# A change to a kernel

A Trainium2 kernel in raw Bass. Each change is traced through the code before it is run; then its result is given, and at the end why.

## The inputs

From the reference program:

~~~python
D_MODEL = 1024
BATCH = 1
SEQ = 512
DEPTH = 2
HEAD_DIM = 64
N_HEADS = D_MODEL // HEAD_DIM
ATTN_DIM = N_HEADS * HEAD_DIM
D_FF = 256 * ((8 * D_MODEL // 3 + 255) // 256)
ROPE_THETA = 10000.0
RMS_EPS = 1e-6
N_A_LAYERS = DEPTH // 2
N_B_LAYERS = DEPTH - N_A_LAYERS
MOBA_BLOCK = 256
MOBA_TOPK = 3
MOBA_Q_CHUNK = 16
DILATED_BRANCHES = ((128, 1), (512, 4), (2048, 16))
N_BRANCHES = len(DILATED_BRANCHES)
N_SUBLAYERS = 3
kernel_name = "yoco_moba_longnet_macaron_adaln"
_drawn_inputs = setup_inputs
def setup_inputs(seed: int = 0) -> dict:
    key = jax.random.key(seed)
    ks = jax.random.split(key, 17)
    D, F = D_MODEL, D_FF
    def w(k, shape, fan_in, gain=1.0):
        return jax.random.normal(k, shape, jnp.float32) * (gain * fan_in ** -0.5)
    def norm_gain(k, shape):
        return 1.0 + 0.05 * jax.random.normal(k, shape, jnp.float32)
    return {
        "x": jax.random.normal(ks[0], (BATCH, SEQ, D), jnp.float32),
        "c": jax.random.normal(ks[1], (BATCH, D), jnp.float32),
        "ada_w": w(ks[2], (DEPTH, D, N_SUBLAYERS * 3 * D), D, 0.5),
        "ada_b": 0.02 * jax.random.normal(ks[3], (DEPTH, N_SUBLAYERS * 3 * D), jnp.float32),
        "norm_g": norm_gain(ks[4], (DEPTH, N_SUBLAYERS, D)),
        "ffn_w_gate": w(ks[5], (DEPTH, 2, D, F), D),
        "ffn_w_up": w(ks[6], (DEPTH, 2, D, F), D),
        "ffn_w_down": w(ks[7], (DEPTH, 2, F, D), F),
        "moba_w_qkv": w(ks[8], (N_A_LAYERS, D, 3 * ATTN_DIM), D),
        "moba_w_o": w(ks[9], (N_A_LAYERS, ATTN_DIM, D), ATTN_DIM),
        "kv_ada_w": w(ks[10], (D, 2 * D), D, 0.5),
        "kv_ada_b": 0.02 * jax.random.normal(ks[11], (2 * D,), jnp.float32),
        "kv_norm_g": norm_gain(ks[12], (D,)),
        "kv_w": w(ks[13], (D, N_BRANCHES * 2 * ATTN_DIM), D),
        "dil_w_q": w(ks[14], (N_B_LAYERS, D, N_BRANCHES * ATTN_DIM), D),
        "dil_w_o": w(ks[15], (N_B_LAYERS, ATTN_DIM, D), ATTN_DIM),
        "final_g": norm_gain(ks[16], (D,)),
    }
def setup_inputs(seed=0):
    import zlib
    import numpy as np
    out = dict(_drawn_inputs(seed))
    spreads = {}
    factors = {'ada_b': 2.789, 'norm_g': 3.48, 'kv_ada_b': 8.0, 'kv_norm_g': 8.0}
    for name, (base, spread) in spreads.items():
        noise = np.random.default_rng([zlib.crc32(name.encode()), seed]).standard_normal(out[name].shape)
        drawn = base * np.exp(spread * noise) if base else spread * noise
        out[name] = __import__('jax').numpy.asarray(drawn.astype(out[name].dtype))
    for name, factor in factors.items():
        out[name] = (out[name] * factor).astype(out[name].dtype)
    return out
~~~

## The kernel

This version passes the check below. Parts that the changes do not touch are left out, as marked.

~~~python
from contextlib import ExitStack
import numpy as np
import concourse.bass as bass
from concourse import mybir
F32 = mybir.dt.float32
F32R = mybir.dt.float32r
BF16 = mybir.dt.bfloat16
ALU = mybir.AluOpType
ACT = mybir.ActivationFunctionType
P = 128
D = 1024
S = 512
F = 2816
HEADS = 16
HD = 64
# ... lines 16 to 18 left out
TT = S // P
G = HEADS // 4
HALF = HD // 2
NB = 3
UNIT = 1024
PAIR = 256
# ... lines 25 to 45 left out
FIRST_COLS = 2 * P
# ... lines 47 to 60 left out
STEPS, EARLY, PRE = 16, 4, 6
# ... lines 62 to 67 left out
READ_OUT = {"mixA": {1: ((0, 0),), 2: ((0, 1),), 7: ((1, 0),), 8: ((1, 1),), 15: ((2, 0), (2, 1))},
# ... lines 69 to 72 left out
OUT_K = 6
OUT_N = OUT_K * P
# ... lines 75 to 85 left out
TAIL_BANK = {"woA": (0, 1, 2, 3, 4, 6, 5, 0), "woB": (0, 1, 2, 4, 5, 6, 7, 0)}
# ... lines 87 to 89 left out
def build(nc, x_t, c_col, ada_first, ada, ada_bias, gains, gate_up, down, mixa_w, kv_w, mixb_w, cos_t, sin_t,
          mask_a, mask_b, ident_in, out):
    with ExitStack() as ctx:
        def sem(name):
            return ctx.enter_context(nc.semaphore(name))
        def sb(stack, name, shape, dt=F32):
            return stack.enter_context(nc.sbuf_tensor(name, shape, dt))
# ... lines 97 to 104 left out
        ident = sb(ctx, "ident", [P, P])
# ... lines 106 to 133 left out
        with ExitStack() as mixer_space:
            cos = sb(mixer_space, "cos", [P, S])
            sin = sb(mixer_space, "sin", [P, S])
            rotated = sb(mixer_space, "rotated", [P, 2, S])
            rot_st = sb(mixer_space, "rot_st", [P, 2, 2, S], F32R)
            v_out = sb(mixer_space, "v_out", [P, 4, TT, 2, HD], F32R)
            q_st = sb(mixer_space, "q_st", [P, 2, NB, S], F32R)
            k_hi = sb(mixer_space, "k_hi", [P, 2, NB, S], F32R)
# ... lines 142 to 149 stand in the diff
            m_b = sb(mixer_space, "m_b", [P, TT, 6 * P], BF16)
            negmax = sb(mixer_space, "negmax", [P, 2])
            denom = sb(mixer_space, "denom", [P, 4])
            rdenom = sb(mixer_space, "rdenom", [P, 2])
        ps = ctx.enter_context(nc.psum_tensor("ps", [P, 8, 512], F32))
        flat = ps[:].rearrange("p b n -> p (b n)")
        rb = ps[:, 4, :]
        stat = ps[:, 5, 0:TT]
        first_ps = [ps[:, (6, 7, 5)[k % 3], 0:2] for k in range(KT)]
        ada_ps = flat[:, 6 * 512:6 * 512 + ADA_W]
# ... lines 160 to 165 stand in the diff
            return nc.dram_tensor(name, shape, F32, kind="Internal").ap()
        dram_q = {"A": scratch("qa", (G, 1, 2, 2, P, S)), "B": scratch("qb", (G, NB, 2, 2, P, S))}
        dram_k = {"A": scratch("ka", (G, 1, 2, 2, P, S)), "B": scratch("kb", (G, NB, 2, 2, P, S))}
        dram_v = {"A": scratch("va", (G, 1, 4, P, TT * 2 * HD)), "B": scratch("vb", (G, NB, 4, P, TT * 2 * HD))}
        w_landed = [sem("w_landed0"), sem("w_landed1")]
        w_hi_done = sem("w_hi_done")
# ... lines 172 to 197 left out
        q_direct = sem("q_direct")
        q_landed, k_landed, v_landed = sem("q_landed"), sem("k_landed"), sem("v_landed")
        rot_hi_done, rot_lo_done = sem("rot_hi_done"), sem("rot_lo_done")
        v_hi_done = sem("v_hi_done")
        rb_kept_done = sem("rb_kept_done")
        s_done, negmax_done, exp_done = sem("s_done"), sem("negmax_done"), sem("exp_done")
# ... lines 204 to 209 stand in the diff
        h_read = sem("h_read")
        y_done, out_stored = sem("y_done"), sem("out_stored")
        carrier = sem("carrier")
        def classes(ap):
            return ap.rearrange("p (c l) -> p c l", c=4)
        def by_class(ap):
            return ap.rearrange("p (l c) -> p c l", c=4)
        def h_count(name):
            order = ("ffn0", "mixA", "woA", "ffn1", "kv", "ffn2", "mixB", "woB", "ffn3")
# ... lines 219 to 221 left out
        def groups(eng, is_a, group):
# ... lines 223 to 231 left out
        def w_split_hi(act, u, slot, n=UNIT, first=False):
# ... lines 233 to 235 left out
            nc.scalar.copy(w_hi[:, slot, 0:n], w_raw[:, slot, 0:n]).then_inc(w_hi_done, 1)
# ... lines 237 to 244 left out
        def pe_k_tile(bank, slot, k4, in_hi, in_lo, k, last_k):
            for j in range(2):
                cols = slice(k4 * PAIR + j * P, k4 * PAIR + (j + 1) * P)
                mm = three_passes(ps[:, bank + j, :], w_hi[:, slot, cols], w_lo[:, slot, cols],
                                  in_hi[:, k, :], in_lo[:, k, :], k == 0, k == last_k)
            return mm
        def pe_k_tile_v(bank, slot, k4, k, last_k, in_hi=h_hi, in_lo=h_lo):
            cols = slice(k4 * PAIR, (k4 + 1) * PAIR)
            for t in range(TT):
                o = ps[:, bank + t // 2, (t % 2) * PAIR:(t % 2 + 1) * PAIR]
                tokens = slice(t * P, (t + 1) * P)
                mm = three_passes(o, in_hi[:, k, tokens], in_lo[:, k, tokens],
# ... lines 257 to 264 left out
        def pe_first_stats(pe):
            pe.wait_ge(sq_taken, KT - 1)
            for t in range(TT):
                mm = nc.tensor.matmul(stat[:, t:t + 1], tmp[:, 2, t * P:(t + 1) * P], ones[:, 0:1],
                                      start=True, stop=True)
            mm.then_inc(stat_done, 1)
        def pe_first_col(pe, k):
            if k in FIRST_ON_PE:
                pe.wait_ge(first_landed[2 * k + 1], 16)
                for half in range(2):
                    for r in range(FIRST_ROWS):
                        cols = slice(r * FIRST_COLS + half * P, r * FIRST_COLS + (half + 1) * P)
# ... lines 277 to 280 left out
            for v in range(2 * k, 2 * k + (1 if k in FIRST_ON_PE else 2)):
                for half in range(2):
                    mm = nc.tensor.matmul(first_ps[k][:, half:half + 1],
                                          ada0[:, v, half * P:(half + 1) * P], ones[:, 0:1],
                                          start=k not in FIRST_ON_PE and v % 2 == 0 and half == 0, stop=True, skip_group_check=True)
            mm.then_inc(col_summed, 1)
            if k == KT - 1:
                pe.sem_inc(ada_summed, 2)
        def pe_first_pairs(pe):
            for k in range(KT):
# ... lines 291 to 296 left out
                for pair in range(2):
                    for half in range(2):
                        c = (2 * pair + k % 2) * PAIR + half * P
                        mm = three_passes(ps[:, 2 * pair + half, :], w_hi[:, j % 2, c:c + P],
                                          w_lo[:, j % 2, c:c + P], h_hi[:, k, :], h_lo[:, k, :],
                                          k == 0, k == KT - 1)
                    if k == KT - 1 and pair == 0:
                        mm.then_inc(first_pair, 1)
                if k % 2 == 1:
                    mm.then_inc(unit_used, 1)
                if k + 2 < KT:
                    pe_first_col(pe, k + 2)
        def pe_stats(pe, r, name=None):
# ... lines 310 to 315 left out
            for t in range(TT):
                mm = nc.tensor.matmul(stat[:, t:t + 1], tmp[:, 2, t * P:(t + 1) * P], ones[:, 0:1],
                                      start=True, stop=True)
            mm.then_inc(stat_done, 1)
# ... lines 320 to 326 left out
        def pe_ada_sum(pe, block):
            pe.wait_ge(ada_added, adds_before(block) + KT)
            pe.wait_ge(mod_ready, block)
            for n in range(KT):
                cols = slice(n * P, (n + 1) * P)
                mm = nc.tensor.transpose(ada_ps[:, cols], ada_acc[:, cols], ident[:])
            mm.then_inc(ada_summed, 1)
        def pe_pair(pe, u0, pair, bank, ks, in_hi, in_lo, k_ready=None, between=None):
            last_k, k = sum(ks) - 1, 0
            for j, kn in enumerate(ks):
# ... lines 337 to 339 left out
                for k4 in range(kn):
                    if k_ready is not None:
                        k_ready(pe, k)
                    mm = pe_k_tile(bank, j % 2, k4, in_hi, in_lo, k, last_k)
                    k += 1
                mm.then_inc(unit_used, 1)
# ... lines 346 to 389 left out
        def pe_out_part(pe, name, part):
            tile, ks = part
            if ks[0] == 0:
                out_unit_ready(pe, name, tile)
                if tile < 3:
                    pe.wait_ge(pair_free, PAIR0[name] + (1 if tile < (2 if name == "woA" else 1) else 2))
                else:
                    pe.wait_ge(part_added, (0 if name == "woA" else KT) + tile - 2)
            for k in ks:
                if tile == 0 and k < OUT_BY_POOL:
                    pe.wait_ge(out_in_low, (0 if name == "woA" else OUT_BY_POOL) + k + 1)
                elif tile == 0:
                    pe.wait_ge(h_lo_done, h_count(name) + k + 1)
                cols = slice(k * P, (k + 1) * P)
                mm = three_passes(ps[:, tile % 3, :], w_hi[:, tile % 2, cols], w_lo[:, tile % 2, cols],
                                  h_hi[:, k, :], h_lo[:, k, :], k == 0, k == OUT_K - 1)
            if ks[-1] == OUT_K - 1:
                mm.then_inc(unit_used, 1)
        def pe_out_tail(pe, name, tile, k):
            slot, c = tile // 4, (tile % 4 * 2 + k - OUT_K) * P
            if k == OUT_K:
                if tile % 4 == 0:
                    out_unit_ready(pe, name, 8 + slot)
                if tile == 0:
                    pe.wait_ge(h_lo_done, h_count(name) + OUT_K + 1)
                scored = G * STEPS * (1 if name == "woA" else 2)
                if tile < 3:
# ... lines 417 to 424 stand in the diff
                    pe.wait_ge(o_done, scored)
            elif tile == 0:
                pe.wait_ge(h_lo_done, h_count(name) + KT)
            mm = three_passes(ps[:, TAIL_BANK[name][tile], :], w_hi[:, slot, c:c + P], w_lo[:, slot, c:c + P],
                              h_hi[:, k, :], h_lo[:, k, :], k == OUT_K, k == KT - 1)
            if k == KT - 1:
                mm.then_inc(unit_used if tile % 4 == 3 else tile_done, 1)
        def pe_kv(pe):
# ... lines 433 to 436 left out
            with pe.Fori(0, G * NB // 2) as i:
                pe_pair(pe, i * 8 + u0, i * 4 + p0 - 2, 0, FULL_KS, kv_h_hi, kv_h_lo, h_ready)
                pe_pair(pe, i * 8 + u0 + 2, i * 4 + p0 - 1, 2, FULL_KS, kv_h_hi, kv_h_lo)
                for j in range(4):
# ... lines 441 to 444 left out
                    for k in (2 * j, 2 * j + 1):
                        cols = slice(k % 2 * 2 * PAIR, (k % 2 + 1) * 2 * PAIR)
                        for t in range(TT):
                            tokens = slice(t * P, (t + 1) * P)
                            mm = three_passes(ps[:, V_BANK + t, :], kv_h_hi[:, k, tokens], kv_h_lo[:, k, tokens],
                                              w_hi[:, j % 2, cols], w_lo[:, j % 2, cols], k == 0, k == KT - 1)
                    mm.then_inc(unit_used, 1)
        def pe_mixer(pe, name):
            layer = name[-1]
            is_a = layer == "A"
            nb = 1 if is_a else NB
            u0, p0, h0 = UNIT0[name], PAIR0[name], h_count(name)
            st0, hd0 = (0, 0) if is_a else (STEPS * G, HEADS)
            def tiles(s):
                return s % 4 + 1 if is_a else 6
            def substep(g, n):
# ... lines 461 to 464 left out
                if is_a:
# ... lines 466 to 470 left out
                    if pair == 2:
                        mm = pe_k_tile_v(bank, unit % 2, k % 4, k, KT - 1)
                    else:
                        mm = pe_k_tile(bank, unit % 2, k % 4, h_hi, h_lo, k, KT - 1)
                else:
                    if n % 4 == 0:
                        pe.wait_ge(pair_free, g * 3 + p0 + pair + (1 if unit in (0, 2, 4) else 2))
                    for j in range(2):
                        kt = 2 * (n % 4) + j
                        cols = slice(kt * P, (kt + 1) * P)
                        if n < 4:
                            pe.wait_ge(h_lo_done, h0 + kt + 1)
                        mm = three_passes(ps[:, unit % 3, :], w_hi[:, unit % 2, cols],
                                          w_lo[:, unit % 2, cols], h_hi[:, kt, :], h_lo[:, kt, :],
                                          kt == 0, kt == KT - 1)
                if n % 4 == 3:
                    mm.then_inc(unit_used, 1)
                elif n > 20 - 1 and not is_a and isinstance(g, int) and g == G - 1:
                    mm.then_inc(h_read, 1)
            def score(a, s):
                sl, i = (s // 4) % 2, s % 4
                if i == 0:
                    pe.wait_ge(k_landed, a * 512 + 128 * (hd0 + s // 4) + 128)
                    pe.wait_ge(q_landed, a * 256 + 64 * (hd0 + s // 4) + 64)
                    if s == 0 and not is_a:
                        pe.wait_ge(q_direct, a * 64 + 64)
                if s >= 1:
                    pe.wait_ge(negmax_done, a * STEPS + st0 + s)
                tile, past = slice(i * P, (i + 1) * P), slice(0, (i + 1) * P)
                if is_a:
                    qs = [q_st[:, sl, 0, tile]]
                    keys = [(k_hi[:, sl, 0, past], k_lo[:, sl, 0, past], scores[:, past])]
                else:
                    keys = [(k_hi[:, sl, 0, :], k_lo[:, sl, 0, :], scores[:, 0:4 * P])]
                    for b in (1, 2):
                        keys.append((k_hi[:, sl, b, tile], k_lo[:, sl, b, tile],
                                     scores[:, (3 + b) * P:(4 + b) * P]))
                    qs = [q_st[:, sl, b, tile] for b in range(NB)]
                for q, (kh, kl, o) in zip(qs, keys):
                    nc.tensor.matmul(o, q, kh, start=True, stop=False)
                    mm = nc.tensor.matmul(o, q, kl, start=False, stop=True)
                mm.then_inc(s_done, 1)
            def transpose_p(a, s):
                st = a * STEPS + st0 + s
                pe.wait_ge(exp_done, st + 1)
                if s >= 1:
                    pe.wait_ge(pt_lo_done, st)
                for n in range(tiles(s)):
                    mm = nc.tensor.transpose(pt_ps[:, n * P:(n + 1) * P], probs[:, s % 2, n * P:(n + 1) * P],
# ... lines 520 to 531 stand in the diff
                for n in range(tiles(s)):
# ... lines 533 to 543 stand in the diff
                                             o_rows[:, t, hp * P:(hp + 1) * P], ident[:])
                mm.then_inc(ot_done, 1)
            def group(g, a, following):
                if a is None:
                    for n in range(24):
                        substep(g, n)
# ... lines 550 to 552 left out
                wo = "wo" + layer
                def early(n):
                    if following is not None:
                        substep(following, n)
                    else:
                        pe_out_part(pe, wo, OUT_AHEAD[n])
# ... lines 559 to 564 left out
                for s in range(STEPS):
                    subs = steps.get(s, ()) if gemm else ()
                    score(a, s)
                    if s == (12 if is_a else 11):
                        transpose_o(a, 0)
                    if s == 15:
# ... lines 571 to 576 stand in the diff
                        substep(g, n)
# ... lines 578 to 591 stand in the diff
            wo, a = "wo" + layer, G - 1
            for s in range(STEPS):
                subs = OUT_SUBSTEPS.get(s, ())
                score(a, s)
                if s == (12 if is_a else 11):
                    transpose_o(a, 0)
                for part in subs[:1]:
# ... lines 599 to 604 stand in the diff
                    pe_out_part(pe, wo, part)
                if s == 15:
                    pe_out_tail(pe, wo, 2, OUT_K)
# ... lines 608 to 620 stand in the diff
            for k in (OUT_K, KT - 1):
                pe_out_tail(pe, wo, KT - 1, k)
        def ada_dma(sp, block, k, first=False):
            slot = k % ADA_SLOTS
            if not first:
                sp.wait_ge(ada_added, adds_before(block) + k - ADA_SLOTS + 1)
            sp.dma_start(ada_raw[:, slot, :], ada[block, k]).then_inc(ada_landed[slot], 16)
        def ada_add(dve, block, k):
# ... lines 629 to 636 left out
            else:
                dve.wait_ge(ada_added, adds_before(block) + k)
                nc.vector.scalar_tensor_tensor(out=ada_acc[:], in0=ada_raw[:, slot, :],
                                               scalar=c_act[:, k:k + 1], in1=ada_acc[:],
                                               op0=ALU.mult, op1=ALU.add).then_inc(ada_added, 1)
# ... lines 642 to 649 left out
        def first_add(dve, chunk, rows):
# ... lines 651 to 654 left out
            for r in rows:
                for v in FIRST_CHUNKS[chunk]:
# ... lines 657 to 659 left out
                    else:
                        dve.wait_ge(ada_added, n - 1)
                        nc.vector.scalar_tensor_tensor(out=acc, in0=ada0[:, v, r * FIRST_COLS:(r + 1) * FIRST_COLS],
                                                       scalar=c_act[:, row:row + 1], in1=acc,
                                                       op0=ALU.mult, op1=ALU.add).then_inc(ada_added, 1)
                    n += 1
        def first_mod(dve, k):
            dve.wait_ge(col_summed, k + 1)
            nc.vector.tensor_tensor(mod[:, 0, k:k + 1], first_ps[k][:, 0:1], mod_bias[:, 0, k:k + 1],
                                    ALU.add).then_inc(col_stored, 1)
# ... lines 670 to 673 left out
        def mod_store(dve, block):
            dve.wait_ge(ada_summed, block + 1)
            nc.vector.tensor_reduce(mod_sum[:], ada_ps.rearrange("p (n l) -> p n l", n=KT),
                                    mybir.AxisListType.X, ALU.add).then_inc(lanes_summed, 1)
            dve.wait_ge(lanes_summed, block - 1)
            at = slice(block, block + 1) if isinstance(block, int) else bass.ds(block, 1)
            nc.vector.tensor_tensor(mod[:, at, :], mod_sum[:].rearrange("p (o n) -> p o n", o=1),
                                    mod_bias[:, at, :], ALU.add).then_inc(mod_ready, 1)
# ... lines 682 to 720 left out
        def dve_first(dve):
# ... lines 722 to 728 left out
            def low(k):
                dve.wait_ge(h_hi_done, k + 1)
                nc.vector.scalar_tensor_tensor(out=h_lo[:, k, :], in0=tmp[:, 3 + k % 2, :],
                                               scalar=mod[:, 0, k:k + 1], in1=h_hi[:, k, :].bitcast(F32),
                                               op0=ALU.add, op1=ALU.subtract).then_inc(h_lo_done, 1)
            for n in range(1, KT):
# ... lines 735 to 737 left out
                nc.vector.tensor_tensor(tmp[:, 2, :], tmp[:, 0 if n == 1 else 2, :], tmp[:, SQ_SLOT[n % 4], :],
                                        ALU.add).then_inc(sq_taken, 1)
            w_split_lo(dve, 0, 0)
            dve.wait_ge(consts_in, 16 * 3)
            nc.vector.tensor_scalar(mod_sum[:], mod_bias[:, 1, :], 1.0, None, ALU.add).then_inc(col_stored, 1)
# ... lines 743 to 775 left out
        def act_first(act):
# ... lines 777 to 793 left out
            nc.scalar.activation(silu_g[:, 0, :], ps[:, 0, :], ACT.Silu).then_inc(silu_done, 1)
            act.wait_ge(unit_used, 4)
            nc.scalar.activation(silu_g[:, 1, :], ps[:, 2, :], ACT.Silu).then_inc(silu_done, 1)
            w_split_hi(act, 5, 1)
            for b in range(2):
                act.wait_ge(pair_free, b + 3)
                nc.scalar.copy(act_hi[:, b:b + 1, :], prod[:, b:b + 1, :]).then_inc(act_hi_done, 1)
# ... lines 801 to 809 left out
        def next_rows(dve, block, rows):
            h0 = h_count("ffn2")
            def low(k):
                dve.wait_ge(h_hi_done, h0 + k + 1)
                nc.vector.scalar_tensor_tensor(out=h_lo[:, k, :], in0=next_tmp[:, k % 2, :],
                                               scalar=mod[:, block, k:k + 1], in1=h_hi[:, k, :].bitcast(F32),
                                               op0=ALU.add, op1=ALU.subtract).then_inc(h_lo_done, 1)
# ... lines 817 to 867 left out
        def dve_residual(dve, name, u0, p0, ks, r, res, block, factor, col_n, ada_block=None):
# ... lines 869 to 873 left out
            def body(i, last):
                for b in range(2):
# ... lines 876 to 883 left out
                    for j in range(2):
                        n = i * 4 + 2 * b + j
                        nc.vector.scalar_tensor_tensor(
                            out=x[:, bass.ds(n, 1), :], in0=ps[:, 2 * b + j:2 * b + j + 1, :],
                            scalar=g_col[:, bass.ds(n, 1)], in1=x[:, bass.ds(n, 1), :], op0=ALU.mult,
                            op1=ALU.add).then_inc(x_first if j == 0 else pair_free, 1)
                    for j in range(2):
# ... lines 891 to 893 left out
                        nc.vector.tensor_tensor(tmp[:, 2, :], tmp[:, 2, :], tmp[:, j, :],
                                                ALU.add).then_inc(sum_done, 1)
# ... lines 896 to 898 left out
        def act_ffn(act, f, r_next):
            name = f"ffn{f}"
            u0, p0 = UNIT0[name], PAIR0[name]
            def body(i, last=False):
                for b in range(2):
# ... lines 904 to 906 left out
                    nc.scalar.activation(silu_g[:, b, :], ps[:, 2 * b, :], ACT.Silu).then_inc(silu_done, 1)
# ... lines 908 to 911 left out
                    nc.scalar.copy(act_hi[:, t, :], prod[:, b:b + 1, :]).then_inc(act_hi_done, 1)
# ... lines 913 to 1026 left out
        def rope_multiply(dve, x1, x2, rope_n, halves=(0, 1)):
# ... lines 1028 to 1036 left out
        def rope_add(pool, pair, n):
# ... lines 1038 to 1041 left out
            nc.gpsimd.tensor_tensor(rotated[:, 1, :], tmp[:, 2, :], tmp[:, 3, :],
                                    ALU.add).then_inc(rope_done, 1)
        def rot_high(act, n, busy, busy_n):
            act.wait_ge(rope_done, n * 2 + 2)
            act.wait_ge(busy, busy_n)
            nc.scalar.copy(rot_st[:, 0], rotated[:]).then_inc(rot_hi_done, 1)
# ... lines 1048 to 1059 left out
        def v_high(act, bank, n, used):
            act.wait_ge(unit_used, used)
            act.wait_ge(v_stored, n * 16)
            for half in range(2):
                nc.scalar.copy(v_part(half, 0), v_ps(bank, half)).then_inc(v_hi_done, 1)
        def v_low(dve, bank, n, halves=(0, 1)):
# ... lines 1066 to 1076 left out
        v_both = (v_out[:], q_st[:].rearrange("p l b s -> p (l b s)")[:, 0:4 * TT * 2 * HD]
# ... lines 1078 to 1083 left out
        def act_kv(act, block):
            u0, n0 = UNIT0["kv"], rope_before("kv") // 2
            def body(i):
# ... lines 1087 to 1093 left out
                for half in range(2):
                    for q in range(2):
                        nc.scalar.copy(v_both_part(q, half, 0), v_both_ps(q, half)).then_inc(v_hi_done, 1)
            act.wait_ge(xar_done, KT * NORMS.index("ffn2"))
            nc.scalar.copy(rb_kept[:], rb).then_inc(rb_kept_done, 1)
# ... lines 1099 to 1130 left out
        def pool_kv(pool):
            p0 = PAIR0["kv"]
            with pool.Fori(0, G * NB // 2) as i:
# ... lines 1134 to 1138 left out
                for q in range(2):
                    pool.wait_ge(pair_free, i * 4 + p0 + 2 + q + 3)
                    pool.sem_inc(carrier, 1)
                    pool.dma_start(dram_v["B"].rearrange("g b j p n -> (g b) j p n")
                                   .rearrange("(n q) j p e -> n q j p e", q=2)[i, q].rearrange("j p n -> p j n"),
                                   v_both[q].rearrange("p j t a d -> p j (t a d)").bitcast(F32)).then_inc(v_stored, 16)
# ... lines 1145 to 1168 left out
        def load_rows(sp, tile, dram, a, j, copy, part, landed, n_b=None):
# ... lines 1170 to 1175 left out
        def head_free(sp, layer, a, j, done):
# ... lines 1177 to 1181 left out
            sp.wait_ge(done, (a * 4 + (0 if layer == "A" else HEADS) + j - 1) * 4 + 1)
        def load_k(sp, layer, a, j):
            if j == 0:
                sp.wait_ge(k_stored, (a + 1) * 16 if layer == "A" else 16 * 16)
# ... lines 1186 to 1189 left out
        def load_v(sp, layer, a, j):
            if j == 0:
                sp.wait_ge(v_stored, (a + 1) * 16 if layer == "A" else 16 * 16)
# ... lines 1193 to 1216 left out
        def mixer_bases(name):
            is_a = name[-1] == "A"
# ... lines 1219 to 1274 left out
        def act_mixer(act, name):
            is_a, nb, hd0, st0 = mixer_bases(name)
            u0 = UNIT0[name]
            rope0 = rope_before(name) // 2
            def rot(g, pair):
                if is_a:
# ... lines 1281 to 1286 left out
            def exp(a, s):
                w = (s % 4 + 1 if is_a else 6) * P
                act.wait_ge(negmax_done, a * STEPS + st0 + s + 1)
                nc.scalar.activation(probs[:, s % 2, 0:w], probs[:, s % 2, 0:w], ACT.Exp,
                                     bias=negmax[:, s % 2:s % 2 + 1], scale=-1.0,
                                     accum_out=denom[:, s % 4:s % 4 + 1]).then_inc(exp_done, 1)
# ... lines 1293 to 1299 stand in the diff
                n = slice(n, n + 1) if isinstance(n, int) else bass.ds(n, 1)
                nc.scalar.copy(att[:, n, :], ps[:, bank:bank + 1, :]).then_inc(att_done, 1)
            def group(g, a, gemm, attend, early):
                def split(j):
                    if gemm:
                        out = isinstance(g, int) and g * 6 + j >= 6 * G
                        w_split_hi(act, g * 6 + u0 + j, j % 2, OUT_N if out else UNIT)
                if not attend:
# ... lines 1308 to 1314 left out
                    if is_a:
# ... lines 1316 to 1320 left out
                for s in range(STEPS):
                    if s == (12 if is_a else 11):
# ... lines 1323 to 1330 left out
                    if gemm and is_a and s == 14:
# ... lines 1332 to 1344 left out
            wo, a = "wo" + name[-1], G - 1
# ... lines 1346 to 1359 left out
        def act_out_in(act, name, k):
# ... lines 1361 to 1364 left out
            if k >= OUT_K - 2:
                act.wait_ge(att_done, (0 if name == "woA" else KT) + k + 2)
            nc.scalar.copy(classes(h_hi[:, k, :]), out_view(name)(att[:, k, :])).then_inc(h_hi_done, 1)
        def act_out_high(act, name, n):
            w_split_hi(act, UNIT0[name] + n, n % 2, OUT_N if n < 8 else UNIT)
        def act_out_last(act, name):
            act.wait_ge(ot_done, KT if name == "woA" else 2 * KT)
            nc.scalar.copy(classes(h_hi[:, KT - 1, :]),
                           out_view(name)(ps[:, OT_BANK[name[-1]], :])).then_inc(h_hi_done, 1)
            act.wait_ge(h_hi_done, h_count(name) + KT)
            act.sem_inc(att_done, 1)
        def act_out_tail(act, name, r):
            u0 = UNIT0[name]
            act.wait_ge(stat_done, r)
            act.wait_ge(rope_done, 16 if name == "woA" else 64)
# ... lines 1380 to 1400 left out
        def dve_out_add(dve, name, n):
            dve.wait_ge(unit_used, UNIT0[name] + n + 1)
            nc.vector.scalar_tensor_tensor(out=x[:, n, :], in0=ps[:, n % 3, :], scalar=g_col[:, n:n + 1],
                                           in1=x[:, n, :], op0=ALU.mult, op1=ALU.add).then_inc(part_added, 1)
        def dve_out_tail(dve, name, r):
            u0 = UNIT0[name]
            dve_out_in(dve, name, KT - 1, ps[:, OT_BANK[name[-1]], :])
            def add_square(n):
                dve.wait_ge(sq_done, n + 8 * r + 1)
                dve.wait_ge(sum_done, n - 1 + 9 * (r - 1))
                nc.vector.tensor_tensor(tmp[:, 2, :], tmp[:, 2, :], tmp[:, n % 2, :],
                                        ALU.add).then_inc(sum_done, 3 if n == KT - 1 else 1)
            for n in range(KT):
                if n % 4 == 3:
                    dve.wait_ge(unit_used, u0 + 9 + n // 4)
                else:
                    dve.wait_ge(tile_done, (0 if name == "woA" else 6) + n - n // 4 + 1)
                if n == 0:
                    dve.wait_ge(part_added, KT if name == "woA" else 2 * KT)
                nc.vector.scalar_tensor_tensor(out=x[:, n, :], in0=ps[:, TAIL_BANK[name][n], :],
                                               scalar=g_col[:, n:n + 1], in1=x[:, n, :], op0=ALU.mult,
                                               op1=ALU.add).then_inc(x_first, 1)
# ... lines 1423 to 1427 left out
        def dve_mixer(dve, name, g_block, col_n):
            is_a, nb, hd0, st0 = mixer_bases(name)
            u0, rope0 = UNIT0[name], rope_before(name)
            dve.wait_ge(tables_in, TABLES[name])
            def negated_max(a, s):
                i = s % 4
                w = (i + 1 if is_a else 6) * P
                mask = m_a[:, (3 - i) * P:TT * P] if is_a else m_b[:, i, :]
                dve.wait_ge(s_done, a * STEPS + st0 + s + 1)
                dve.sem_inc(carrier, 1)
                nc.vector.tensor_tensor_reduce(
                    out=probs[:, s % 2, 0:w], in0=scores[:, 0:w], in1=mask, scale=-(HD ** -0.5),
                    scalar=FAR, op0=ALU.add, op1=ALU.min,
                    accum_out=negmax[:, s % 2:s % 2 + 1]).then_inc(negmax_done, 1)
            def o_scale(a, s):
                st = a * STEPS + st0 + s
# ... lines 1444 to 1462 stand in the diff
                if is_a and pair == 2:
                    v_low(dve, mixa_bank(g, pair), g, (half,))
                elif is_a:
                    bank = mixa_bank(g, pair)
                    rope_multiply(dve, bank, bank + 1, g * 4 + rope0 + 2 * pair, (half,))
                else:
                    rope_multiply(dve, 2 * pair % 3, (2 * pair + 1) % 3, g * 6 + rope0 + 2 * pair, (half,))
            def rot_n(g, pair):
                return g * (2 if is_a else 3) + rope0 // 2 + pair
            def group(g, a, gemm, attend, early):
# ... lines 1473 to 1476 left out
                if not attend:
                    for pair in range(3):
# ... lines 1479 to 1485 left out
                        if pair < 2 or not is_a:
# ... lines 1487 to 1493 left out
                for s in range(STEPS):
                    negated_max(a, s)
                    if s in SPLIT_LO:
                        split(SPLIT_LO[s])
                    halves = READ_OUT[name].get(s, ()) if gemm and not (first and s <= 2) else ()
                    for pair, half in halves[:1]:
                        read_out(g, pair, half)
                    if s >= 1:
# ... lines 1502 to 1514 stand in the diff
            groups(dve, is_a, lambda g: group(g, g - 1, True, True, True))
            group(G - 1, G - 2, True, True, False)
            wo, a = "wo" + name[-1], G - 1
            dve.wait_ge(mod_ready, g_block + 1)
            nc.vector.tensor_scalar(g_col[:], mod[:, g_block, :], 1.0, None, ALU.mult).then_inc(col_ready, 1)
            dve.wait_ge(col_ready, col_n)
            dve_out_in(dve, wo, OUT_BY_POOL)
            for s in range(STEPS):
                negated_max(a, s)
                if s in OUT_LOW:
                    dve_out_low(dve, wo, OUT_LOW[s])
                if s >= 1:
# ... lines 1527 to 1540 stand in the diff
            p0, rope0 = PAIR0[name], rope_before(name)
            def group(g, last=False):
                for pair in range(3):
                    p = g * 3 + p0 + pair
                    if is_a and pair == 2:
                        if last:
                            out_low()
                        v_store(pool, p, dram_v["A"][g, 0])
                        continue
                    n = g * (2 if is_a else 3) + rope0 // 2 + pair
# ... lines 1551 to 1553 left out
                    if not is_a:
                        if pair == 2:
                            pool.wait_ge(q_direct, g * 64 + 64)
                        rot_store(pool, n, dram_q["B"][g, pair], q_stored)
                    elif pair == 0:
                        rot_store(pool, n, dram_q["A"][g, 0], q_stored)
                    else:
                        rot_store(pool, n, dram_k["A"][g, 0], k_stored)
            def out_low():
                for k in range(OUT_BY_POOL):
                    pool_out_in(pool, "wo" + layer, k)
# ... lines 1565 to 1568 left out
            w_split_lo(pool, UNIT0["wo" + layer] + 9, 1)
        block = ctx.enter_context(nc.Block())
        @block.sync
        def _(sp):
# ... lines 1573 to 1579 left out
            sp.dma_start(ident[:], ident_in).then_inc(consts_in, 16)
# ... lines 1581 to 1718 left out
def pack_out(w):
    parts = [np.pad(pack_pair(w[:OUT_N, n * P:(n + 1) * P]), ((0, 0), (0, UNIT - OUT_N))) for n in range(KT)]
# ... lines 1721 to 1728 left out
def kernel(**inputs):
# ... lines 1730 to 1739 left out
    def halves(w):
# ... lines 1741 to 1790 left out
~~~

## The check

Each version is built for the chip and then run in the instruction-level simulator with its race detector on. The run must end, and the outputs must be finite and agree with the reference within bounds. A version can fail by a data race, a semaphore race, a deadlock, NaN or inf, wrong values, a read of memory that it has not written, or a refusal by the build. The simulator fills memory that was never written with NaN and refuses most reads of bytes that still belong to an earlier tile.

## Change 1, to the kernel above

~~~diff
--- before.py
+++ after.py
@@ -142,8 +142,8 @@
             k_lo = sb(mixer_space, "k_lo", [P, 2, NB, S], F32R)
             v_st = sb(mixer_space, "v_st", [P, 2, NB, TT, 2, HD], F32R)
             probs = sb(mixer_space, "probs", [P, 2, 6 * P])
-            pt_hi = sb(mixer_space, "pt_hi", [P, 2, 6 * P], F32R)
-            pt_lo = sb(mixer_space, "pt_lo", [P, 2, 6 * P], F32R)
+            pt = sb(mixer_space, "pt", [P, 2, 2, 6 * P], F32R)
+            o_cols = sb(mixer_space, "o_cols", [P, 2, 2 * HD])
             o_rows = sb(mixer_space, "o_rows", [P, TT, 4 * HD])
             att = sb(mixer_space, "att", [P, KT, S])
             m_a = sb(mixer_space, "m_a", [P, TT * P], BF16)
@@ -160,6 +160,7 @@
         scores = flat[:, 4 * 512:4 * 512 + 6 * P]
         pt_ps = flat[:, 6 * 512:6 * 512 + 6 * P]
         O_BANK = {"A": 5, "B": 3}
+        turned_ps = ps[:, 7, 4 * HD:8 * HD]
         OT_BANK = {"A": 7, "B": 3}
         V_BANK = 4
         def scratch(name, shape):
@@ -204,6 +205,7 @@
         t_done, pt_hi_done, pt_lo_done = sem("t_done"), sem("pt_hi_done"), sem("pt_lo_done")
         pv_done, rd_done, o_done = sem("pv_done"), sem("rd_done"), sem("o_done")
         o_sum_done = sem("o_sum_done")
+        o_folded, o_turned = sem("o_folded"), sem("o_turned")
         ot_done = sem("ot_done")
         att_done = sem("att_done")
         out_in_low = sem("out_in_low")
@@ -417,8 +419,10 @@
                     pe.wait_ge(part_added, (0 if name == "woA" else KT) + (7, 8, 6)[tile])
                 elif tile == KT - 1:
                     pe.wait_ge(x_first, X_FIRST[name] + 1)
-                elif TAIL_BANK[name][tile] in (6, 7):
+                elif TAIL_BANK[name][tile] == 6:
                     pe.wait_ge(pt_lo_done, scored)
+                elif TAIL_BANK[name][tile] == 7:
+                    pe.wait_ge(o_done, scored)
                 elif name == "woB" or tile == 4:
                     pe.wait_ge(negmax_done, scored)
                 elif tile == 6:
@@ -520,12 +524,14 @@
                                              ident[:])
                 mm.then_inc(t_done, 1)
             def weigh_v(a, s):
-                sl, o_ps = (s // 4) % 2, ps[:, O_BANK[layer], 0:2 * HD]
+                sl = (s // 4) % 2
                 pe.wait_ge(pt_lo_done, a * STEPS + st0 + s + 1)
                 if s % 4 == 0:
                     pe.wait_ge(v_landed, a * 64 + 16 * (hd0 + s // 4) + 16)
-                if s >= 1:
+                if s >= 1 and is_a:
                     pe.wait_ge(o_done, a * STEPS + st0 + s)
+                elif s >= 1:
+                    pe.wait_ge(o_folded, a * STEPS + s)
                 if not is_a and s in (0, 9):
                     pe.wait_ge(att_done, a * 2 + 2 * (st0 // STEPS) + (1 if s == 0 else 2))
                 n_last = tiles(s) - 1
@@ -533,11 +539,26 @@
                     b, t = (0, n) if n < 4 else (n - 3, s % 4)
                     cols = slice(n * P, (n + 1) * P)
                     v_both = v_st[:, sl, b, t].rearrange("p h d -> p (h d)")
-                    nc.tensor.matmul(o_ps, pt_hi[:, s % 2, cols], v_both, start=n == 0, stop=False)
-                    mm = nc.tensor.matmul(o_ps, pt_lo[:, s % 2, cols], v_both, start=False, stop=n == n_last)
+                    if is_a:
+                        o_ps = ps[:, O_BANK["A"], 0:2 * HD]
+                        nc.tensor.matmul(o_ps, pt[:, s % 2, 0, cols], v_both, start=n == 0, stop=False)
+                        mm = nc.tensor.matmul(o_ps, pt[:, s % 2, 1, cols], v_both, start=False, stop=n == n_last)
+                    else:
+                        mm = nc.tensor.matmul(ps[:, O_BANK["B"], 0:2 * P], v_both, pt[:, s % 2, :, cols],
+                                              start=n == 0, stop=n == n_last)
                 mm.then_inc(pv_done, 1)
+            def turn_o(a, s):
+                if is_a:
+                    return
+                pe.wait_ge(o_folded, a * STEPS + s + 1)
+                pe.wait_ge(pt_lo_done, a * STEPS + st0 + min(s + 2, STEPS))
+                if s >= 1:
+                    pe.wait_ge(o_done, a * STEPS + st0 + s)
+                nc.tensor.transpose(turned_ps[:, 0:2 * HD], o_cols[:, s % 2, :], ident[:]).then_inc(o_turned, 1)
             def transpose_o(a, hp):
-                pe.wait_ge(o_done, a * STEPS + st0 + (9 if hp == 0 else 16))
+                pe.wait_ge(o_done, a * STEPS + st0 + (16 if hp == 1 else 9 if is_a else 8))
+                if not is_a:
+                    pe.wait_ge(o_folded, a * STEPS + (9 if hp == 0 else 16))
                 pe.wait_ge(att_done, a * 2 + 2 * (st0 // STEPS) + hp + 1)
                 for t in range(TT):
                     mm = nc.tensor.transpose(ps[:, OT_BANK[layer], t * P:(t + 1) * P],
@@ -571,6 +592,8 @@
                         early(0)
                     for n in subs[:1]:
                         substep(g, n)
+                    if s >= 3:
+                        turn_o(a, s - 3)
                     if s >= 1:
                         transpose_p(a, s - 1)
                     for n in subs[1:]:
@@ -578,14 +601,17 @@
                     if s >= 2:
                         weigh_v(a, s - 2)
                 early(1)
+                turn_o(a, 13)
                 transpose_p(a, 15)
                 weigh_v(a, 14)
                 early(2)
                 weigh_v(a, 15)
+                turn_o(a, 14)
                 early(3)
-                transpose_o(a, 1)
+                turn_o(a, 15)
                 if following is None:
                     early(4)
+                transpose_o(a, 1)
             group(0, None, 1)
             groups(pe, is_a, lambda g: group(g, g - 1, g + 1))
             group(G - 1, G - 2, None)
@@ -599,6 +625,8 @@
                     pe_out_part(pe, wo, part)
                 if s == 15:
                     pe_out_tail(pe, wo, 0, OUT_K)
+                if s >= 3:
+                    turn_o(a, s - 3)
                 if s >= 1:
                     transpose_p(a, s - 1)
                 for part in subs[1:]:
@@ -608,13 +636,17 @@
                 if s >= 2:
                     weigh_v(a, s - 2)
             pe_out_tail(pe, wo, 3, OUT_K)
+            turn_o(a, 13)
             transpose_p(a, 15)
             weigh_v(a, 14)
             pe_out_tail(pe, wo, 1, OUT_K)
             weigh_v(a, 15)
-            pe_out_tail(pe, wo, 4, OUT_K)
+            turn_o(a, 14)
+            for tile in (4,) if is_a else (4, 5):
+                pe_out_tail(pe, wo, tile, OUT_K)
+            turn_o(a, 15)
             transpose_o(a, 1)
-            for tile in (5, 6):
+            for tile in (5, 6) if is_a else (6,):
                 pe_out_tail(pe, wo, tile, OUT_K)
             for tile in range(KT - 1):
                 pe_out_tail(pe, wo, tile, KT - 1)
@@ -1293,7 +1325,7 @@
             def round_pt(a, s):
                 w = (s % 4 + 1 if is_a else 6) * P
                 act.wait_ge(t_done, a * STEPS + st0 + s + 1)
-                nc.scalar.copy(pt_hi[:, s % 2, 0:w], pt_ps[:, 0:w]).then_inc(pt_hi_done, 1)
+                nc.scalar.copy(pt[:, s % 2, 0, 0:w], pt_ps[:, 0:w]).then_inc(pt_hi_done, 1)
             def att_copy(a, hp):
                 act.wait_ge(ot_done, a * 2 + 2 * (st0 // STEPS) + hp + 1)
                 bank, n = OT_BANK[name[-1]], a * 2 + hp
@@ -1444,19 +1476,42 @@
                 dve.wait_ge(exp_done, st + 1)
                 nc.vector.reciprocal(rdenom[:, s % 2:s % 2 + 1],
                                      denom[:, s % 4:s % 4 + 1]).then_inc(rd_done, 1)
-                dve.wait_ge(pv_done, st + 1)
-                parts = ps[:, O_BANK[name[-1]], 0:2 * HD].rearrange("p (h d) -> p d h", h=2)
-                o_sum = ps[:, O_BANK[name[-1]], (2 + s % 2) * HD:(3 + s % 2) * HD]
+                if is_a:
+                    dve.wait_ge(pv_done, st + 1)
+                    halves, o_sum = ps[:, O_BANK["A"], 0:2 * HD], ps[:, O_BANK["A"], (2 + s % 2) * HD:(3 + s % 2) * HD]
+                else:
+                    dve.wait_ge(o_turned, a * STEPS + s + 1)
+                    halves, o_sum = turned_ps[:, 0:2 * HD], turned_ps[:, (2 + s % 2) * HD:(3 + s % 2) * HD]
+                parts = halves.rearrange("p (h d) -> p d h", h=2)
                 nc.vector.tensor_reduce(o_sum, parts, mybir.AxisListType.X, ALU.add).then_inc(o_sum_done, 1)
                 dve.wait_ge(rd_done, st + 1)
                 dve.wait_ge(o_sum_done, st + 1)
                 j = s // 4
                 nc.vector.tensor_scalar(o_rows[:, s % 4, j * HD:(j + 1) * HD], o_sum,
                                         rdenom[:, s % 2:s % 2 + 1], None, ALU.mult).then_inc(o_done, 1)
+            def o_fold(a, s):
+                dve.wait_ge(pv_done, a * STEPS + st0 + s + 1)
+                parts = ps[:, O_BANK["B"], 0:2 * P].rearrange("p (x q) -> p q x", x=2)
+                nc.vector.tensor_reduce(o_cols[:, s % 2, :], parts, mybir.AxisListType.X, ALU.add).then_inc(o_folded, 1)
+            def o_finish(a, s):
+                if is_a and s >= 2:
+                    o_scale(a, s - 2)
+                if not is_a and s >= 3:
+                    o_scale(a, s - 3)
+                if not is_a and s >= 2:
+                    o_fold(a, s - 2)
+            def o_finish_last(a):
+                if not is_a:
+                    o_scale(a, 13)
+                    o_fold(a, 14)
+                o_scale(a, 14)
+                if not is_a:
+                    o_fold(a, 15)
+                o_scale(a, 15)
             def split_pt(a, s):
                 w = (s % 4 + 1 if is_a else 6) * P
                 dve.wait_ge(pt_hi_done, a * STEPS + st0 + s + 1)
-                nc.vector.tensor_tensor(pt_lo[:, s % 2, 0:w], pt_ps[:, 0:w], pt_hi[:, s % 2, 0:w].bitcast(F32),
+                nc.vector.tensor_tensor(pt[:, s % 2, 1, 0:w], pt_ps[:, 0:w], pt[:, s % 2, 0, 0:w].bitcast(F32),
                                         ALU.subtract).then_inc(pt_lo_done, 1)
             def read_out(g, pair, half):
                 dve.wait_ge(unit_used, g * 6 + u0 + 2 * pair + 2)
@@ -1502,13 +1557,11 @@
                         split_pt(a, s - 1)
                     for pair, half in halves[1:]:
                         read_out(g, pair, half)
-                    if s >= 2:
-                        o_scale(a, s - 2)
+                    o_finish(a, s)
                     if gemm and s in ROT_LO[name]:
                         rot_low(dve, rot_n(g, ROT_LO[name][s]))
                 split_pt(a, 15)
-                o_scale(a, 14)
-                o_scale(a, 15)
+                o_finish_last(a)
                 if early:
                     split(8)
             group(0, None, True, False, True)
@@ -1527,14 +1580,12 @@
                     split_pt(a, s - 1)
                 for k in OUT_IN.get(s, ()):
                     dve_out_in(dve, wo, k)
-                if s >= 2:
-                    o_scale(a, s - 2)
+                o_finish(a, s)
                 if s in OUT_ADD:
                     dve_out_add(dve, wo, OUT_ADD[s])
             dve_out_add(dve, wo, 7)
             split_pt(a, 15)
-            o_scale(a, 14)
-            o_scale(a, 15)
+            o_finish_last(a)
         def pool_mixer(pool, name):
             layer = name[-1]
             is_a, nb, hd0, st0 = mixer_bases(name)
~~~

### Trace

1. Inventory, in diff order.
 - SBUF: `pt_hi` and `pt_lo` become one `pt` [P, 2, 2, 768] F32R, and `o_cols` [P, 2, 128] F32 is new.
 - PSUM: `turned_ps` is bank 7, columns 256:512.
 - Semaphores: `o_folded` and `o_turned` are new.
 - `pe_out_tail`: the bank 7 wait becomes `o_done`.
 - `weigh_v`: for B, V becomes stationary and `pt` moving. Output is bank 3, columns 0:256, and the wait is `o_folded`.
 - `turn_o`: new PE transpose, B only. `transpose_o` gets new waits.
 - PE order: `turn_o(s-3)` goes before `transpose_p(s-1)`, and `transpose_o(a, 1)` goes after `early(4)`. In the B tail, tile 5 moves ahead of `transpose_o(a, 1)`.
 - ACT: `round_pt` writes `pt[..., 0, ...]`.
 - DVE: `o_scale` reads `turned_ps` for B. `o_fold`, `o_finish` and `o_finish_last` are new, and `split_pt` writes half 1.

2. Space and names. The two old buffers held 2*768*4 = 6144 B each per partition; `pt` holds 12288 B, the same total. `o_cols` adds 1024 B. The full total cannot be formed from the printed lines. Every printed use of the old names is replaced.

3. Is the new arithmetic the same? The matmul gives `v_both.T @ pt`: K = 128 keys, M = 128 (hi/lo of V by d), N = 2*128 (hi/lo of P by query). Columns are x*128+q, matching `"p (x q) -> p q x"`. The fold sums x into `o_cols` [(h d), q]. The transpose gives [q, (h d)], and `"p (h d) -> p d h"` sums h. All four products remain, multiplied by the same `rdenom`.

4. Legality. N = 256 fp32 fits one 2 KiB bank. Both operands are F32R in SBUF. The moving operand is a three-dimensional pattern against a flat output of 256. The printed lines show no other matmul of this form, and the element counts agree. Whether the builder wants equal ranks is not shown. `o_cols`, `ident` and the output are all F32. The fold and the reduces have one PSUM input each and write 4-byte elements.

5. Bank 3 accumulation. `start=n == 0` opens the group and twelve old matmuls become six; nothing else goes to bank 3 between them. `weigh_v(s)` waits `o_folded >= a*16+s`, which is fold s-1. For s = 0 the wait is on `att_done`, behind `transpose_o(a-1, 1)`, which itself waits `o_folded >= (a-1)*16+16`. GEMM units use banks 0 to 2 and scores use 4 and 5.

6. `transpose_o(a, 0)` in bank 3 at step 11. PE has issued up to `weigh_v(8)`. The waits are `o_done` 8 (rows 0..7, which are columns j = 0, 1 of `o_rows`) and `o_folded` 9 (fold 8, so bank 3 is drained). Both come in DVE step 10: `o_scale(7)`, then `o_fold(8)`. `weigh_v(9)` waits for the attention copy. DVE's next bank 3 read, fold 9, waits `pv_done` for that matmul, so ACT and DVE do not meet there.

7. Bank 7 is shared: `pt_ps` covers its columns 0:256, and the PSUM rule is per bank and quadrant. Can DVE's `o_scale` meet PE or ACT? At step s PE does score(s), turn(s-3), transpose_p(s-1), weigh(s-2). DVE does max(s), split(s-1), scale(s-3), fold(s-2).
 - Before turn(s-3): `pt_lo_done` st+s-1 means split(s-2) and its `round_pt` are over, and `o_done` s-3 means scale(s-4) is over.
 - transpose_p(s-1) follows on PE. scale(s-3) is queued behind split(s-1), whose wait on `pt_hi_done` implies `t_done` for that transpose and the end of ACT's read.
 - The next bank 7 writer, turn(s-2), waits `o_done` for scale(s-3). transpose_p(s) and ACT's `round_pt(s)` lie behind it.

8. Edges of bank 7. At s = 1 and 2 there is no turn; step 2's transpose_p(1) waits split(0), and no scale of this group has begun. From the previous group, `transpose_o(a-1, 1)` waited for all sixteen `o_done`, so transpose_p(a, 0) cannot meet scale(15). At the end, turn(13) needs split 14, fold 13 and scale 12, all in DVE step 15. transpose_p(15) follows, and scale(13) sits behind split(15). turn(14) uses `min(16, 16)` = 16, so split 15 is over. turn(15) waits scale(14).

9. Do the last steps form a cycle? PE: turn13, transpose_p15, weigh14, weigh15, turn14, turn15. DVE: split15, scale13, fold14, scale14, fold15, scale15. weigh15 needs fold14, which needs weigh14 and scale13, hence turn13. turn14 needs fold14 and scale13. scale14 needs turn14. fold15 needs weigh15. turn15 needs fold15 and scale14. The order is acyclic. First trip: weigh(0) at step 2, fold(0) at DVE step 2, turn(0) at step 3, scale(0) at DVE step 3; also acyclic.

10. `o_cols` reuse. fold(s) overwrites the slot read by turn(s-2). scale(s-1), queued just before it, waited `o_turned` s, which covers turn(s-2). fold(a, 0) follows scale(a-1, 15), which waited for every turn.

11. `denom[:, s % 4]` now has a reader one step later. scale(s-3) runs in DVE step s, and exp(s+1) writes the same slot. exp(s+1) waits `negmax_done` of max(s+1), queued after scale(s-3) on strict-FIFO DVE. The reciprocal has completed because scale's own `rd_done` wait needed it. `rdenom` alternates as before.

12. `pt` reuse. `round_pt(s)` waits `t_done(s)`. transpose_p(s) follows weigh_v(s-2) on PE, whose matmuls complete in program order according to the Trainium skill's TensorE page. split follows round. For s = 15, weigh(13) precedes transpose_p(15).

13. Counts. `o_folded` and `o_turned` rise only in B, 16 per group from zero, and their waits use `a * STEPS` without `st0`. `o_done`, `o_sum_done` and `pv_done` still rise once per step in both layers. The load wait `(a*4 + ... + j-1)*4 + 1` is met, even if its semaphore is `o_done`, by scale(4(j-1)) at step 4j-1, before step 4j needs the load.

14. Output tail. For woB, tile 6 uses bank 7 and waits `o_done` 128, after every scale. Tile 5, bank 6, now runs before turn(15) and waits `pt_lo_done` 128, already met by turn(14). Its weight slot is the one made ready for tile 4. Its open group in bank 6 is untouched by a transpose into bank 7. Bank 3 is in no woB tail entry. For woA the order of tiles is as before.

15. `transpose_o(a, 1)` after `early(4)`: can this hang? `early(4)` is `pe_out_part` with `OUT_AHEAD[4]`. Should it need an input that ACT makes only after copying attention column 5, PE and ACT would wait on each other. Columns below `OUT_BY_POOL` come by `out_in_low` from Pool. `OUT_AHEAD`, `OUT_BY_POOL` and ACT's order there are left out, so no cycle can be shown and the question remains a risk.

16. Weighing. No printed line gives a race, a stale read or a cycle. The riskiest new access is `turn_o` into bank 7 beside `pt_ps`; it is closed by `pe.wait_ge(pt_lo_done, a * STEPS + st0 + min(s + 2, STEPS))` together with the `o_done` wait. Residual risks are the unseen early part (a hang) and the builder's view of the mixed-rank matmul. The forecast is a pass.

Verdict before the run: it passes the check (chance of passing: 77 in 100).

### Result

The version passed the check.

## Why change 1 passed

A near version deadlocked:

~~~text
DeadlockException: Deadlock detected!
simulate(): machine quiescent with 16 timeline(s) still parked — deadlock:
  Core 0: ACT waits for PE, PE waits for DVE, DVE waits for ACT.
  The program has branches, so an instruction said to be still to come may never run.
  Core 0: ACT is stuck at I-2699 (TensorCopy, kernel.py:1328): t_done (Sem176) is 63 and must be >= 64. PE I-11744 (Matmult, kernel.py:523) would add 1, but comes 7 instructions after I-11736, where PE is stuck; 64 more instructions would add to it.
  Core 0: PE is stuck at I-11736 
~~~

From that version to this one:

~~~diff
--- before.py
+++ after.py
@@ -420,5 +420,5 @@
                 elif tile == KT - 1:
                     pe.wait_ge(x_first, X_FIRST[name] + 1)
-                elif TAIL_BANK[name][tile] == 6 or name == "woA":
+                elif TAIL_BANK[name][tile] == 6:
                     pe.wait_ge(pt_lo_done, scored)
                 elif TAIL_BANK[name][tile] == 7:
~~~

Two places could break most easily.

First, `turned_ps` shares bank 7 with part of `pt_ps`. `turn_o` waits for `pt_lo_done` at `min(s + 2, STEPS)`, and `o_scale` stands behind `split_pt(a, s - 1)`. With `turn_o`'s `o_done` wait for the previous `o_scale`, PE, ACT and DVE therefore take turns on the bank.

Second, PE issues `pe_out_tail(pe, wo, 3, OUT_K)` before `transpose_p(a, 15)`. Tile 3's wait must not need that transpose. In woA tile 3 uses bank 3, and `elif TAIL_BANK[name][tile] == 6:` does not catch it. No other printed branch catches it either.

The near version added `or name == "woA"`. Tile 3 then waits for `pt_lo_done` at 4 * 16 = 64. The 64th increment is `split_pt(15)` of mixer A's last group, which waits for `round_pt(15)`. That is ACT's TensorCopy, stuck with `t_done` at 63 of 64. The 64th `t_done` comes from `transpose_p(a, 15)`, queued on PE behind the tile. This is the reported cycle ACT, PE, DVE. PE's blocked line is cut off in the message, so tile 3 is the likely one; it is the only woA tail with that wait printed just before the transpose. The deciding rule comes from the code: a wait must not need work queued later on its own engine.

The trace in hindsight. The forecast was right. Steps 7, 8 and 9 decided it: the bank 7 order through `pt_lo_done` and `o_done`, and the acyclic end of the group. Step 14 checked the woB tail but for woA said only that "the order of tiles is as before"; it never set tile 3's wait against `transpose_p(a, 15)`, where the near version hangs. Step 15 rested on the left-out `OUT_AHEAD`, `OUT_BY_POOL` and ACT order; the result settles that `early(4)` before `transpose_o(a, 1)` does not hang in the simulator. It also settles step 4's doubt whether the builder takes the three-dimensional moving operand against a flat output, and step 2's space. A run on a chip: not run.

To carry over. When a bank or a wait condition changes in a tail whose tiles are interleaved with the last transposes, check for every layer and tile which increment meets the wait, and that no producer of it depends on an instruction queued later on the waiting engine.
